# A change to a kernel

A Trainium2 kernel in Tile. Each change is traced through the code before it is run; then its result is given, and at the end why.

## The inputs

From the reference program:

~~~python
D_MODEL = 1024
BATCH = 1
SEQ = 2048
DEPTH = 1
DEC_BATCH = 1
DEC_SEQ = 64
PAST_LEN = 4096
CHUNK = 64
Q_BLOCK = 128
H_A = 4
DK_A = 64
DV_A = 2 * DK_A
W_A = H_A * DV_A
H_B = 4
DK_B = 128
DV_B = 128
W_B = H_B * DV_B
QK_A = H_A * 2 * DK_A
QK_B = H_B * DK_B
W_IN = 2 * QK_A + 2 * W_A + 2 * QK_B + 2 * W_B + 2 * D_MODEL
EPS = 1e-6
kernel_name = "hybrid_diffattn_retention_stream_step"
_drawn_inputs = setup_inputs
def setup_inputs(seed: int = 0) -> dict:
    key = jax.random.key(seed)
    ks = jax.random.split(key, 20)
    f32 = jnp.float32
    nrm = lambda k, shape: jax.random.normal(k, shape, f32)
    return {
        "x_prompt": nrm(ks[0], (BATCH, SEQ, D_MODEL)),
        "x_sample": nrm(ks[1], (DEC_BATCH, DEC_SEQ, D_MODEL)),
        "cache_k_diff": nrm(ks[2], (DEPTH, DEC_BATCH, PAST_LEN, H_A, 2, DK_A)),
        "cache_v_diff": nrm(ks[3], (DEPTH, DEC_BATCH, PAST_LEN, H_A, DV_A)),
        "state_ret": nrm(ks[4], (DEPTH, DEC_BATCH, H_B, DK_B, DV_B)),
        "norm_g": 1.0 + 0.02 * nrm(ks[5], (DEPTH, D_MODEL)),
        "w_in": nrm(ks[6], (DEPTH, D_MODEL, W_IN)) * D_MODEL ** -0.5,
        "b_gate": 0.01 * nrm(ks[7], (DEPTH, 2, D_MODEL)),
        "qn_g": 1.0 + 0.02 * nrm(ks[8], (DEPTH, DK_A)),
        "kn_g": 1.0 + 0.02 * nrm(ks[9], (DEPTH, DK_A)),
        "lam_q1": 0.1 * nrm(ks[10], (DEPTH, DK_A)),
        "lam_k1": 0.1 * nrm(ks[11], (DEPTH, DK_A)),
        "lam_q2": 0.1 * nrm(ks[12], (DEPTH, DK_A)),
        "lam_k2": 0.1 * nrm(ks[13], (DEPTH, DK_A)),
        "subln_g": 1.0 + 0.02 * nrm(ks[14], (DEPTH, DV_A)),
        "w_o_diff": nrm(ks[15], (DEPTH, W_A, D_MODEL)) * W_A ** -0.5,
        "w_o_ret": nrm(ks[16], (DEPTH, W_B, D_MODEL)) * W_B ** -0.5,
        "w_out": nrm(ks[17], (DEPTH, D_MODEL, D_MODEL)) * D_MODEL ** -0.5,
    }
def setup_inputs(seed=0):
    import zlib
    import numpy as np
    out = dict(_drawn_inputs(seed))
    spreads = {}
    factors = {'b_gate': 8.0, 'qn_g': 8.0, 'lam_q1': 8.0, 'lam_q2': 3.18, 'subln_g': 8.0}
    for name, (base, spread) in spreads.items():
        noise = np.random.default_rng([zlib.crc32(name.encode()), seed]).standard_normal(out[name].shape)
        drawn = base * np.exp(spread * noise) if base else spread * noise
        out[name] = __import__('jax').numpy.asarray(drawn.astype(out[name].dtype))
    for name, factor in factors.items():
        out[name] = (out[name] * factor).astype(out[name].dtype)
    return out
~~~

## The kernel

This version passes the check below. Parts that the changes do not touch are left out, as marked.

~~~python
from contextlib import ExitStack
import numpy as np
import concourse.bass as bass
import concourse.tile as tile
from concourse import mybir
F32 = mybir.dt.float32
F32R = mybir.dt.float32r
F16 = mybir.dt.float16
AF = mybir.ActivationFunctionType
ALU = mybir.AluOpType
AX = mybir.AxisListType
PSUM = bass.MemoryType.PSUM
POOLED = (0, 2, 4, 6)
T = 2048
NS = 64
TT = T + NS
D = 1024
KC = 8
# ... lines 19 to 23 left out
GW = 264
FARW = 1920
NEAR0 = 384
BUFS = {"thi": 1, "tlo": 2, "ev": 3, "q": 2, "K": 4, "V": 4, "ath": 2, "atl": 2,
        "ws": 3, "w": 12, "wx": 4, "r_o": 2, "r_sq": 2, "r_y": 1, "r_hi": 1, "r_lo": 1, "state": 1, "S": 12, "wz": 3, "qq": 1,
        "mm": 2, "s": 2, "at": 2, "pv": 1, "tp": 1,
        "oz": 7, "og": 8, "ga": 3, "gb": 3, "wst": 4, "mo": 4, "xr": 8, "cap": 6}
ROOM = {"K": 4, "V": 4}
# ... lines 32 to 37 stand in the diff
LAND = 2000.0
DMA_LAT = 2600.0
QUANT = 6
# ... lines 41 to 47 stand in the diff
                                       "L4 H6 X6 H7 X7 L5 L6 L7").split()]
EIGHTH = [("b11", 0, 0, "a", "mm", None, "s_p1"), ("t2", "S2", 0, "b", "s", None, "s_p6"),
          ("t3", 1, 0, "c", "tp", None, "s_p7"), ("b21", 0, 4, "a", None, "p1", "s_p2"),
          ("t1", "S1", 0, "d", "mm", None, "s_p5"), ("t4", 1, 4, "c", None, "u3", "s_p4"),
          ("b22", "S4", 0, "d", None, "c22", "s_p3")]
ENDING = EIGHTH[:4] + [("t4", 1, 4, "e", "at", None, "s_p4"), EIGHTH[4], ("b22", "S4", 0, "f", "pv", None, "s_p3")]
OPERANDS = [("b11", 0, 0), ("t2", 2, 1), ("t3", 0, 1), ("b21", 1, 0), ("t1", 2, 0), ("t4", 0, 0), ("b22", 1, 1)]
SEVEN = [("mm", "b11", None, "y_p1"), ("s", "t2", None, "y_p6"), ("at", "t1", None, "y_p5"),
         ("s", "t3", "u2", "y_p7"), ("mm", "b21", "s1", "y_p2"), ("s", "t4", "c1", "y_p4"),
         ("at", "b22", "c22", "y_p3")]
HALVES = [[(a, 0, 0), (b, 0, 1), (b, 1, 0), (a, 1, 1)] for a, b in ((0, 1), (1, 0))]
class Res:
    def __init__(self, n):
        self.free = [0.0] * n
class Span:
    def __init__(self, ap, start, n):
# ... lines 64 to 74 stand in the diff
            if t is None and a is not None:
                yield a, k
                a = None
            elif t is not None and a is None:
                a = k
    def place(self, sizes, now):
        got = []
        for n in sizes:
            k = -(-n // GRAIN)
            best = None
            for a, b in self.runs():
                for x in (a, b - k):
                    if b - a >= k:
                        cost = max(now, max(self.at[x:x + k])), b - a
                        if best is None or cost < best[0]:
                            best = cost, x
            if best is None:
                for a, k, w in got:
                    self.at[a:a + k] = w
                return None
            a = best[1]
# ... lines 96 to 102 stand in the diff
        self.turn += 1
class Task:
    def __init__(self, gen, prio, seq):
        self.gen, self.prio, self.seq, self.wake = gen, prio, seq, 0.0
class Hybrid:
    def __init__(self, tc, ins, outs):
        self.tc = tc
        self.nc = tc.nc
        self.i = ins
        self.o = outs
        self.pe = self.act = self.dve = self.pool = self.dma = 0.0
        self.tasks = []
        self.seq = 0
        self.res = {k: Res(n) for k, n in BUFS.items()}
        self.live = {"z": 0, "w": 0, "r": 0}
        self.done = set()
    def spawn(self, gen, prio, zone=None):
        if zone:
            gen = self.counted(gen, zone)
            self.live[zone] += 1
        self.seq += 1
        self.tasks.append(Task(gen, prio, self.seq))
# ... lines 125 to 143 left out
    def take(self, tag, k=1):
        r = self.res[tag]
        if len(r.free) < k:
            yield lambda: len(r.free) >= k
        r.free.sort()
        t = r.free[k - 1]
        del r.free[:k]
        if t > self.pe:
            yield t
    def grab(self, *sizes):
        ar = self.ar
        got = ar.place(sizes, self.pe)
        while got is None:
            turn = ar.turn
            yield lambda: ar.turn != turn
            got = ar.place(sizes, self.pe)
        spans, t = got
        if t > self.pe:
            yield t
        return spans if len(sizes) > 1 else spans[0]
    def fits(self, n):
        w = -(-n // GRAIN)
        run = 0
        for t in self.ar.at:
            run = run + 1 if t is not None and t <= self.pe else 0
            if run == w:
                return True
# ... lines 171 to 176 stand in the diff
        self.res[tag].free += [t] * k
    def P(self, cycles):
# ... lines 179 to 189 left out
    def ld(self, dst, src, nbytes=0):
        self.nc.sync.dma_start(dst, src)
        self.dma = max(self.dma, self.pe) + nbytes / 300.0
        return self.dma + DMA_LAT
# ... lines 194 to 199 stand in the diff
        return pool.tile(shape, dt, tag=tag, name=name or tag, bufs=BUFS[tag])
    def rows(self, pool, n):
        self.ar = Arena(pool.tile([128, n], F32, tag="row", name="row", bufs=1), n)
    def scratch(self):
        tc = self.tc
        self.qT = [tc.dram_tile([4, 128, TT], F32, name=f"qT{i}") for i in range(2)]
        self.kT = [tc.dram_tile([4, 128, TT], F32, name=f"kT{i}") for i in range(2)]
        self.vN = [tc.dram_tile([TT, 512], F32, name=f"vN{i}") for i in range(2)]
        self.vsN = tc.dram_tile([NS, 512], F32, name="vsN")
        self.vbN = tc.dram_tile([TT, 512], F32, name="vbN")
        self.qbT = tc.dram_tile([4, 128, TT], F32, name="qbT")
        self.kbT = tc.dram_tile([4, 128, TT], F32, name="kbT")
# ... lines 212 to 220 left out
    def consts(self):
        nc, i = self.nc, self.i
        cp = self.cp
        def c(name, shape, dt=F32):
            return cp.tile(shape, dt, tag=name, name=name)
# ... lines 226 to 297 left out
    def x_alloc(self, seg):
        xp = self.xp
        n = (512, 576)[seg]
        self.xh[seg] = xp.tile([128, KC, n], F32R, tag=f"xh{seg}", name=f"xh{seg}")
        self.xl[seg] = xp.tile([128, KC, n], F32R, tag=f"xl{seg}", name=f"xl{seg}")
# ... lines 303 to 310 left out
        for j, (src, r, seg, col) in enumerate(tiles):
# ... lines 312 to 342 left out
        st = self.sp.tile([128, 3], F32, tag="x_st", name="x_st")
# ... lines 344 to 351 left out
        t2 = self.A(1, 0, 40)
# ... lines 353 to 362 left out
    def x_stage(self):
        for p in range(4):
# ... lines 365 to 370 left out
            t0 = 1024 + 256 * p
# ... lines 372 to 377 left out
    def x_scaled(self):
# ... lines 379 to 382 left out
        rows = []
# ... lines 384 to 419 left out
    def x_split(self):
        nc = self.nc
        for p in range(4):
            seg, col = p // 2, 256 * (p % 2)
# ... lines 424 to 434 left out
            for k in range(2):
                for c in range(0, 4, 2):
                    ks = slice(4 * k + c, 4 * k + c + 2)
                    hi = self.xh[seg][:, ks, col:col + 256]
                    lo = self.xl[seg][:, ks, col:col + 256]
# ... lines 440 to 467 left out
    def norm_sums(self, j):
        nc = self.nc
        xt, jk, gn, t, tg, r, seg, col, left = self.xin[j]
        st = self.sp.tile([128, 3], F32, tag="x_st", name="x_st")
# ... lines 472 to 487 left out
        ss, ms, y, t, t2 = self.xin[j][9:]
# ... lines 489 to 493 left out
    def norm_scale(self, j):
        xt, jk, gn, tx, tg, r, seg, col, left, ss, ms, y, t, t2 = self.xin[j]
        for k, g in enumerate(gn):
            sl = slice(512 * k, 512 * k + 512)
# ... lines 498 to 501 left out
    def x_tile(self, j):
        nc = self.nc
        xt, t, r, seg, col = self.xq[j]
        self.until(t)
        for q in range(2):
# ... lines 507 to 515 left out
            hi = self.xh[seg][:, 4 * q:4 * q + 4, col:col + r]
            lo = self.xl[seg][:, 4 * q:4 * q + 4, col:col + r]
# ... lines 518 to 527 left out
        self.xt_ready.append(t2)
    def w_load(self):
        for half in range(2):
            for c0, wide in self.order[half]:
                if half == 0 and not wide:
                    yield from self.sum_load(c0)
                    continue
                for q in range(8 if wide else 4):
# ... lines 536 to 538 left out
                    if self.wloads == 8:
                        yield lambda: len(self.xt_ready) > 4
                    yield from self.take(tag)
                    pool = {"ws": self.wp, "ev": self.ep, "tlo": self.ep}.get(tag, self.ap)
                    if wide:
                        st = self.sb(pool, [128, 512], tag, "ws")
                        src = self.i["w_in"][0, 128 * q:128 * q + 128, c0:c0 + 512]
                    else:
                        st = self.sb(pool, [128, 2, 256], tag)
                        src = self.i["w_in"][0, 256 * q:256 * q + 256, c0:c0 + 256] \
                            .rearrange("(c p) n -> p c n", p=128)
                    t = self.ld(st, src, 1 << 18)
                    self.wst.append((st, t, tag))
                    self.wloads += 1
                    yield self.pe
    def w_room(self, wide, nw, q):
        if not wide:
            tags, pool, shape = ("w", "w"), self.wp, [128, 2, 256]
# ... lines 557 to 563 stand in the diff
            self.wroom = [self.sb(pool, shape, tag, n, F32R) for tag, n in zip(tags, ("wh", "wl"))]
        elif u == 0:
            for tag in tags:
                yield from self.take(tag)
            self.wroom = [self.sb(pool, shape, tag, n, F32R) for tag, n in zip(tags, ("wh", "wl"))]
        if not wide:
            return self.wroom, tags
        return [w[:, u] for w in self.wroom], tags if u == shape[1] - 1 else ()
    def either(self, n, *tags):
        f = [self.res[tag].free for tag in tags]
        if max(len(k) for k in f) < n:
            yield lambda: max(len(k) for k in f) >= n
# ... lines 576 to 584 stand in the diff
            if self.pieces[0] is None:
                self.pieces.pop(0)
                yield from self.sum_prep()
# ... lines 588 to 590 left out
    def sum_load(self, c0):
        w = self.i["w_in"][0]
        for i, (tag, pool) in enumerate((("ws", self.wp), ("wz", self.ap))):
# ... lines 594 to 600 left out
    def sum_prep(self):
# ... lines 602 to 604 left out
        lo, up = cols = slice(0, 128), slice(128, 256)
        raw = []
# ... lines 607 to 619 left out
        for k, (name, j, c) in enumerate(OPERANDS):
# ... lines 621 to 632 left out
            done = []
# ... lines 634 to 640 left out
        for (cs, src), t in zip(parts, done):
# ... lines 642 to 673 left out
        self.S[k] = [[self.sb(self.ap, [128, 2, 512], "S", f"{k}{n}", F32R) for _ in range(2)] for n in "hl"]
    def x_sums(self):
# ... lines 676 to 716 left out
        done = []
# ... lines 718 to 726 left out
    def strassen(self, dst, d0, scale=None, grouped=True, last=False):
# ... lines 728 to 732 left out
        for name, src, c0, b, tag, after, fin in (ENDING if last else EIGHTH):
# ... lines 734 to 789 left out
    def s_p2(self, q, ps, tag, t, dst, d0, scale, grouped):
        yield from self.take("ev")
        ev = self.sb(self.ep, [128, 512], "ev")
# ... lines 793 to 809 left out
    def s_out(self, ps, add, t, scale):
        yield from self.take("ev")
        ev = self.sb(self.ep, [128, 512], "ev")
        yield t
        return ev, self.scaled(ev, ps, add, scale, t)
    def s_p5(self, q, ps, tag, t, dst, d0, scale, grouped):
        yield lambda: "u3" in q
        ev, t = yield from self.s_out(ps, q["c"], max(t, q["u3"]), scale)
# ... lines 818 to 825 left out
    def s_p4(self, q, ps, tag, t, dst, d0, scale, grouped):
        yield lambda: "u3" in q
        ev, t = yield from self.s_out(ps, q["c" if q["last"] else "b"], max(t, q["u3"]), scale)
# ... lines 829 to 834 left out
    def s_p3(self, q, ps, tag, t, dst, d0, scale, grouped):
        yield lambda: "c21" in q and (not q["last"] or "u5" in q)
        ev, t = yield from self.s_out(ps, q["b"], max(t, q.get("u5", q["u2"])), scale)
# ... lines 838 to 841 left out
    def w_piece(self, wait):
        wide, nw, q = self.pieces.pop(0)
        n = self.npiece = self.npiece + 1
        yield lambda: len(self.wst) > 0
        st, t, tag = self.wst.pop(0)
# ... lines 847 to 875 left out
    def mm_group(self, ps, n, us, wsl, x, wfirst, last, between=None):
        nc = self.nc
        seg, xsl = x
# ... lines 879 to 901 left out
    def opening(self, fin):
# ... lines 903 to 961 left out
        for j in range(1, 9):
# ... lines 963 to 974 left out
            src, r, seg, col = tiles[j]
# ... lines 976 to 982 left out
    def natural(self, half, fin, fresh=False, wide=False, late=False):
        if fresh and wide:
            yield from self.opening(fin)
            return
        us = []
        tiles = self.xtiles(half)
        per, n = (1, 512) if wide else (2, 256)
        order = [*range(0, len(tiles), per)]
        if late:
            order = order[4:] + order[:4]
        for j0 in order:
            group = tiles[j0:j0 + per]
            yield from self.take("mm")
            ps = self.psum("mm")
            for u, (src, r, seg, col) in enumerate(group):
                if fresh:
                    yield lambda: len(self.xt_ready) > j0 + u
                    yield self.xt_ready[j0 + u]
                self.both = ps[:, :n]
                yield from self.mm_group(ps[:r, n * u:n * u + n], n, us, slice(0, n),
                                         (seg, slice(col, col + r)), False,
                                         j0 == order[-1] and u == len(group) - 1)
                if u < len(group) - 1:
                    yield self.pe
            t0 = 1024 * half + 128 * j0 if j0 < 8 else T
            self.spawn_fin(fin, ps, r, n * len(group), len(group), t0)
            if late and j0 == len(tiles) - 1:
                self.seg1_read = self.pe + LAT
                self.give("V", max(self.seg1_read, self.st(self.xkeep, self.xs.bitcast(F32), 1 << 19)))
            yield self.pe
    def spawn_fin(self, fin, ps, r, n, nu, t0):
        t = self.pe + LAT
        done = fin(ps[:r, :n], r, nu, t0, t) if r == 128 else self.halves(ps[:, :n], n, t, fin, t0)
        self.spawn(done, 0, "w")
    def halves(self, ps, n, t, fin, t0):
        yield from self.take("ev")
        up = self.sb(self.ep, [128, 512], "ev", "up")[:, :n]
# ... lines 1020 to 1023 left out
        yield from self.take("tlo")
        dn = self.sb(self.ep, [128, 512], "tlo", "dn")[0:64, :n]
        t = self.ld(dn, up[64:128], 256 * n)
        yield t + 2000
        self.nc.vector.tensor_add(up[0:64], up[0:64], dn)
# ... lines 1029 to 1038 stand in the diff
        ep = self.ep
        hs = slice(2 * g, 2 * g + nh)
        def fin(ps, r, nu, t0, t, bank="mm"):
            n, ng, rt = 128 * nh * nu, 2 * nh * nu, r * nu
            yield from self.take("ev")
            yield from self.take("tlo")
            raw = self.sb(ep, [128, 512], "ev", "raw")[:r, :n]
            sq = self.sb(ep, [128, 512], "tlo", "sq")[:r, :n]
            ms = self.sp.tile([128, 8], F32, tag="ms", name="ms")[:r, :ng]
            raw3 = raw.rearrange("p (g d) -> p g d", d=64)
            nc.scalar.activation(sq, ps, AF.Square)
            t1 = self.A(n, t)
            if which == "q":
                nc.scalar.copy(raw, ps)
# ... lines 1053 to 1059 left out
            nc.vector.tensor_reduce(ms, sq.rearrange("p (g d) -> p g d", d=64),
                                    axis=AX.X, op=ALU.add)
            t = self.V(n, t1)
            self.give("tlo", t)
# ... lines 1064 to 1092 left out
            hi = self.sb(ep, [128, 512], "thi", dt=F32R)[:, :nh * rt]
            lo = self.sb(ep, [128, 512], "tlo", dt=F32R)[:, :nh * rt]
# ... lines 1095 to 1107 left out
            for d, s, tag, w in zip(dst, (hi, lo), ("thi", "tlo"), (t1, t2)):
                if w > self.pe:
                    yield w
                self.give(tag, self.st(d[hs, :, t0:t0 + rt].rearrange("h p t -> p h t"),
                                       s.bitcast(F32).rearrange("p (h t) -> p h t", h=nh), nh * nu << 16))
            if t0 == T:
                self.fresh.add(which)
        return fin
    def fin_va(self, g, nh=2):
        nc = self.nc
        ep = self.ep
        hs = slice(2 * g, 2 * g + nh)
        def fin(ps, r, nu, t0, t, bank="mm"):
            n, rt = 128 * nh * nu, r * nu
            yield from self.take("ev")
            yield from self.take("thi")
            yield from self.take("tlo")
            raw = self.sb(ep, [128, 512], "ev", "raw")[:r, :n]
            hi = self.sb(ep, [128, 512], "thi", dt=F32R)[:r, :n]
            lo = self.sb(ep, [128, 512], "tlo", dt=F32R)[:r, :n]
            nc.scalar.copy(hi, ps)
            t1 = self.A(n, t)
            nc.scalar.copy(raw, ps)
            t2 = self.A(n, t)
            nc.vector.tensor_sub(lo, ps, hi.bitcast(F32))
            t3 = self.V(n, t1)
            self.give(bank, max(t2, t3))
            if t0 < T:
                dst = self.o["v_prompt"][0, 0, t0:t0 + rt, hs]
            else:
# ... lines 1138 to 1151 stand in the diff
    def fin_vb(self, g=0, nh=4):
        nc = self.nc
        ep = self.ep
        def fin(ps, r, nu, t0, t, bank="mm"):
            n, rt = 128 * nh * nu, r * nu
            yield from self.take("ev")
            raw = self.sb(ep, [128, 512], "ev", "raw")[:r, :n]
            nc.scalar.copy(raw, ps)
            t = self.A(n, t)
            self.give(bank, t)
            yield t
            self.give("ev", self.rows_out(self.vbN[t0:t0 + rt, 256 * g:256 * g + 128 * nh], raw, nu, nh << 16))
        return fin
    def transposed(self, half, dst, d0, scale=None, grouped=True):
        us = []
        groups = [(0, 0, 512), (1, 0, 256), (1, 256, 320)]
        for ct in range(2):
            for k, (seg, col, n) in enumerate(groups):
                yield from self.take("mm")
                ps = self.psum("mm")[:, :n]
                last = ct == 1 and k == len(groups) - 1
                yield from self.mm_group(ps, n, us, slice(128 * ct, 128 * ct + 128),
                                         (seg, slice(col, col + n)), True, last)
                t0 = 1024 * half + 512 * seg + col
                self.spawn(self.fin_t(ps, n, dst[d0 + ct], t0, scale, grouped, self.pe + LAT), 0, "w")
                yield self.pe
    def fin_t(self, ps, n, dst, t0, scale, grouped, t):
        nc = self.nc
        yield from self.take("ev")
        ev = self.sb(self.ep, [128, 512], "ev")[:, :n]
        if scale is None:
            nc.scalar.copy(ev, ps)
        else:
            nc.scalar.mul(ev, ps, scale)
        t = self.A(n, t)
        self.give("mm", t)
        yield t
        self.give("ev", self.put(dst, ev, t0, n, grouped))
# ... lines 1190 to 1198 stand in the diff
        if npr:
            t = self.st(d3[:, g0:g0 + npr // 256, 0:256],
                        ev[:, :npr].rearrange("p (g c) -> p g c", c=256), 512 * npr)
        if n > npr:
            t = self.st(d3[:, :, 256:GW], ev[:, npr:n].rearrange("p (g c) -> p g c", c=8), 1 << 17)
        return t
    def rms_room(self, n):
        if self.ap is self.first:
            spans = yield from self.grab(256, 256, 256)
            yield from self.take("ath")
            yield from self.take("atl")
            o, sq, y = (p[:, :n] for p in spans)
            hi, lo = (self.sb(self.ap, [128, 512], k, None, F32R)[:, :n] for k in ("ath", "atl"))
            def leave(k, t):
                if k in ("r_hi", "r_lo"):
                    self.give({"r_hi": "ath", "r_lo": "atl"}[k], t)
                else:
                    self.drop(spans[("r_o", "r_sq", "r_y").index(k)], t)
        else:
# ... lines 1218 to 1220 left out
            hi, lo = (self.sb(self.tp_, [128, 256], k, None, F32R)[:, :n] for k in ("r_hi", "r_lo"))
            leave = self.give
        return o, sq, y, hi, lo, leave
    def rms_t(self, ps, n, gain, t, tag, eb=None):
        nc = self.nc
        o, sq, y, hi, lo, leave = yield from self.rms_room(n)
        nc.scalar.copy(o, ps)
        t2 = self.A(n, t)
# ... lines 1229 to 1244 left out
        nc.tensor.matmul(mb, self.ones_r, hi, start=True, stop=False)
        nc.tensor.matmul(mb, self.ones_r, lo, start=False, stop=True)
# ... lines 1247 to 1261 left out
        if eb is None:
            nc.vector.scalar_tensor_tensor(out=sq, in0=mb, scalar=EPS, in1=sq, op0=ALU.add, op1=ALU.mult)
# ... lines 1264 to 1267 left out
        nc.vector.tensor_scalar(sq, sq, -0.5, 1.5, op0=ALU.mult, op1=ALU.add)
# ... lines 1269 to 1274 left out
        t = self.V(n + 70, t)
        leave("r_sq", t)
# ... lines 1277 to 1282 stand in the diff
        self.dnear = ap.tile([128, 512], F32, tag="dnear", name="dnear", bufs=1)
        self.ld(self.dnear, self.i["c_dnear"], 1 << 18)
        self.far = False
    def load_head(self, half, h):
        ap = self.ap
        nu = half + 1
        ks = [[None] * nu for _ in range(2)]
        vs = [[None] * nu for _ in range(2)]
        tk = tv = 0
        for u in range(nu):
            usl = slice(1024 * u, 1024 * u + 1024)
            for c in range(2):
# ... lines 1295 to 1297 left out
                    o = 64 * (j ^ c)
                    tk = self.ld(k[o:o + 64].bitcast(F32), self.kT[j][h, 64 * c:64 * c + 64, usl], 1 << 18)
# ... lines 1300 to 1307 stand in the diff
            for j in range(2):
                yield from self.take("V")
                v = self.sb(ap, [128, 8, 128], "V", dt=F32R)
                tv = self.ld(v.bitcast(F32), self.vN[j][usl, 128 * h:128 * h + 128]
                             .rearrange("(t p) e -> p t e", p=128), 1 << 19)
                vs[j][u] = v
        self.heads.append((ks, vs, tk, tv))
    def load_q(self, h, p):
        t0 = 256 * p
        yield from self.take("q")
        q = self.sb(self.ap, [128, 4, 256], "q", dt=F32R)
        for j in range(2):
            qj = self.qT[j][h, :, t0:t0 + 256].rearrange("(c d) t -> d c t", c=2)
            for o in (0, 64):
                t = self.ld(q[o:o + 64, 2 * j:2 * j + 2].bitcast(F32), qj, 1 << 17)
        self.qs.append((q, t))
    def q_loader(self, half):
# ... lines 1325 to 1331 stand in the diff
        k = f"kqv{h // 2}{half}"
        yield lambda: k in self.done
# ... lines 1334 to 1340 left out
    def chunks(self, nk):
        n = nk // 128
        if n <= 4:
            return [(0, nk)]
        if n > 8:
            m = [(0, 512), (512, 512)]
            return m + [(1024 + a, b) for a, b in self.chunks(nk - 1024)]
        last = 4 if n != 5 else 3
        return [(0, nk - 128 * last), (nk - 128 * last, 128 * last)]
    def attn_head(self, half, h):
        yield lambda: len(self.heads) > 0
        ks, vs, tk, tv = self.heads.pop(0)
        yield tk
        for p in range(4 * half, 4 * half + 4):
# ... lines 1355 to 1357 left out
            pair = {"n": 0, "rows": [None, None], "e": [None, None], "t": 0.0}
# ... lines 1359 to 1363 left out
    def qk_block(self, h, p, b, ks, q, pair):
        nc = self.nc
        sp = self.sp
        nk = 256 * p + 128 * b + 128
        qb = nk - 128
# ... lines 1369 to 1375 stand in the diff
                ps = self.psum(bank)[:, :n]
                q1s = q[:, c, 128 * b:128 * b + 128]
# ... lines 1378 to 1388 left out
                nc.vector.tensor_tensor_reduce(
                    out=row[:, k0:k0 + n], in0=ps, in1=tab,
                    scale=-SLOPES[h], scalar=3.0e38, op0=ALU.add, op1=ALU.min,
# ... lines 1392 to 1402 left out
            st.append((row, mx, t))
        self.spawn(self.softmax(st, nk, b, pair), 1, "z")
        yield self.pe
    def softmax(self, st, nk, b, pair):
        nc = self.nc
# ... lines 1408 to 1414 stand in the diff
            if t > self.pe:
                yield t
            for k, sl in enumerate(parts):
                u = row[:, sl]
                nc.scalar.activation(u, u, AF.Exp, bias=mx, scale=-1.0, accum_out=lp[:, k:k + 1])
                t = self.A(sl.stop - sl.start, t, 122)
# ... lines 1421 to 1432 left out
        e = sp.tile([128, 1], F32, tag="a_e", name="a_e", bufs=8)
# ... lines 1434 to 1437 left out
        for sl in parts:
            u0, u1 = (row[:, sl] for row in rows)
            n = sl.stop - sl.start
# ... lines 1441 to 1447 stand in the diff
        pair["t"] = max(pair["t"], t2)
        pair["n"] += 1
    def at_pv(self, h, p, vs, tv, pair, last_pair):
# ... lines 1451 to 1453 left out
        arows = pair["rows"]
# ... lines 1455 to 1459 left out
        done = [0.0]
        def mms(segs, ah, al, t2):
            if t2 > self.pe:
                yield t2
            for kt, s0, n in segs:
# ... lines 1465 to 1469 left out
                for _ in range(3):
                    done[0] = self.P(256)
            self.give("ath", done[0])
            self.give("atl", done[0])
            yield self.pe
        todo = None
        for kp in range(nkt // 2):
            yield from self.take("at")
            at = self.psum("at")
            last = kp == nkt // 2 - 1
            w = 0
            segs = []
            for kt in (2 * kp, 2 * kp + 1):
                s0 = w
                for b in range(2):
                    if last and b == 0 and kt == nkt - 1:
                        continue
                    src = arows[b][:, 128 * kt:128 * kt + 128]
                    nc.tensor.transpose(at[:, w:w + 128], src, self.ident)
                    t = self.P(256)
# ... lines 1490 to 1496 stand in the diff
            yield from self.take("ath")
            yield from self.take("atl")
            ah = self.sb(ap, [128, 512], "ath", dt=F32R)
            al = self.sb(ap, [128, 512], "atl", dt=F32R)
            nc.scalar.copy(ah[:, :w], at[:, :w])
            t1 = self.A(w, t)
            nc.vector.tensor_sub(al[:, :w], at[:, :w], ah[:, :w].bitcast(F32))
            t2 = self.V(w, t1)
            self.give("at", t2)
# ... lines 1506 to 1515 left out
        o, leave = yield from self.rms_t(pv, 256, self.gsub, t, "pv", eb)
        leave("r_o", self.put(self.oaT[h], o, 256 * p, 256, True))
    def sample_attn(self):
        nc = self.nc
        ap, sp = self.ap, self.sp
        held = oall, tails, self.kat, self.vat = yield from self.grab(512, 256, 1024, 1024)
# ... lines 1522 to 1632 left out
        o, leave = yield from self.rms_t(fp, 256, self.gsub, t, "pv")
# ... lines 1634 to 1692 left out
    def sample_pv(self, h, units, tail, tt, te, lp, oall, moved):
        nc = self.nc
        ap, sp = self.ap, self.sp
        lo, up = slice(0, 64), slice(64, 128)
# ... lines 1697 to 1730 left out
        done = [0.0]
# ... lines 1732 to 1744 left out
        for m in range(5):
# ... lines 1746 to 1748 left out
            at = self.psum("at")
            for k in range(nt):
                src = units[m // 2][:, (m % 2) * 512 + 128 * k:(m % 2) * 512 + 128 * k + 128] if m < 4 else tt
# ... lines 1752 to 1792 left out
    def ret_block(self, k, t0, r, first):
# ... lines 1794 to 1799 left out
        vb = vx[:r, 0:512]
# ... lines 1801 to 1841 left out
        state = self.state
# ... lines 1843 to 1854 left out
        else:
            for h in range(4):
                sl = slice(128 * h, 128 * h + 128)
# ... lines 1858 to 1869 left out
        t2 = self.A(512, to)
# ... lines 1871 to 1886 left out
        res = qk[:, 0:4 * r]
# ... lines 1888 to 1926 left out
        self.state = held.ap
# ... lines 1928 to 1936 left out
        self.state, self.t_state = kept
# ... lines 1938 to 1953 left out
        sl = slice(256 * q, 256 * q + 256)
# ... lines 1955 to 1971 left out
        for ct in range(4):
# ... lines 1973 to 2011 left out
        for name, row, col in (("b22", 512, 512), ("b12", 0, 512)):
# ... lines 2013 to 2022 left out
    def out_prep(self):
# ... lines 2024 to 2029 left out
        for g in range(8):
            gsl = slice(GW * g, GW * g + GW)
# ... lines 2032 to 2106 left out
    def m_tile(self, g, br, ct, second, og):
# ... lines 2108 to 2113 left out
        for kt in range(4):
            kp, u = divmod(kt, 2)
# ... lines 2116 to 2144 left out
        a, t2 = self.gm.pop(ct)
# ... lines 2146 to 2204 left out
    def x_rest(self):
        for g in range(8):
# ... lines 2207 to 2209 left out
            for a in range(2):
                for n in range(2):
                    x = self.sb(self.z5, [128, 512], "xr")
                    t0 = 256 * g + 128 * a
# ... lines 2214 to 2217 left out
    def y_quad(self, g):
        nc = self.nc
        q = {"g": g}
        for k, (bank, b, need, done) in enumerate(SEVEN):
            first = need is None
# ... lines 2223 to 2291 left out
        nc.vector.tensor_add(c1, q["at"], c1)
# ... lines 2293 to 2316 left out
    def y_out(self, q, a, n, t):
        yield t
        t0 = 256 * q["g"] + 128 * a
# ... lines 2320 to 2338 left out
        for nh in range(2):
# ... lines 2340 to 2359 left out
        t2 = self.V(512, t)
# ... lines 2361 to 2364 left out
        t2 = self.ld(yt[0:64], yt[64:128], 1 << 17)
# ... lines 2366 to 2371 left out
    def out_stream(self):
        self.spawn(self.gate_prep(), 0)
        self.spawn(self.load_wout(), 2)
        yield lambda: self.wo is not None
        for g in range(8):
            ogs = [[], []]
            for k, (br, half, second) in enumerate(HALVES[g % 2]):
# ... lines 2379 to 2382 left out
        self.z3x.close()
        self.z5 = self.es.enter_context(self.tc.tile_pool(name="p3y", bufs=1, side="right"))
# ... lines 2385 to 2395 left out
            yield from self.y_quad(g)
    def w_stream(self):
# ... lines 2398 to 2418 stand in the diff
            return self.transposed(half, dst, d0, sc, grouped)
        for base, dst, n, sc in ((qb, self.qbT, 2, None), (kb, self.kbT, 2, KB_SCALE)):
            for g in range(n):
                seq.append((base + 256 * g, lambda half, dst=dst, g=g, sc=sc:
                            unit(half, dst, 2 * g, sc, False, False)))
        seq.append((None, "ret"))
        for base, dst, n in ((za, self.zaT, 2), (zb, self.zbT, 2), (ga, self.gaT, 4), (gb, self.gbT, 4)):
            for g in range(n):
# ... lines 2427 to 2433 stand in the diff
        for half in range(2):
            for c0, wide in self.order[half]:
                self.pieces += [None] if half == 0 and not wide else [(wide, nw, q) for q in range(8 if wide else 4)]
                nw += wide
# ... lines 2438 to 2446 left out
        for half in range(2):
            for k, (c0, f, *_) in enumerate(seqs[half]):
# ... lines 2449 to 2454 left out
                if half == 0 and k == len(seqs[0]) - 1:
                    self.done.add("half0")
                    self.marks["half0"] = self.pe
                if half == 0 and k == len(seqs[0]) - 4:
                    self.xt_ready = []
# ... lines 2460 to 2462 left out
        self.z2.close()
        self.z4 = self.es.enter_context(self.tc.tile_pool(name="p3b", bufs=1))
        self.msf = self.z4.tile([128, 8, 64], F32, tag="msf", name="msf")
        self.spawn(self.out_stream(), 8)
    def mark(self, name):
        yield lambda: True
        self.done.add(name)
        self.marks[name] = self.pe
    def attn_zone(self):
        yield lambda: "half0" in self.done and self.live["r"] == 0 and len(self.xt_ready) == 8
        yield self.marks["half0"]
        self.za.close()
        self.ap = self.z1.enter_context(self.tc.tile_pool(name="att", bufs=4, side="right"))
        BUFS.update(ROOM)
        for k, n in ROOM.items():
            self.res[k] = Res(n)
# ... lines 2479 to 2484 stand in the diff
        self.n_spv = 0
        yield from self.sample_attn()
# ... lines 2487 to 2489 left out
        for half in range(2):
            yield lambda: f"kqv0{half}" in self.done
            self.heads, self.qs = [], []
# ... lines 2493 to 2497 left out
        self.z1.close()
        self.z3 = self.es.enter_context(self.tc.tile_pool(name="p3a", bufs=1, side="right"))
        self.z3x = ExitStack()
        self.z3w = self.z3x.enter_context(self.tc.tile_pool(name="p3w", bufs=1, side="right"))
        self.ogs = {(g, br, kp): [] for g in range(8) for br in range(2) for kp in range(2)}
        self.oput = 0
        self.wo = [[], []]
        self.spawn(self.out_prep(), 1)
    def run(self):
        tc, nc = self.tc, self.nc
        es = self.es = ExitStack()
        self.scratch()
        self.cp = es.enter_context(tc.tile_pool(name="cp", bufs=1))
        self.pp = es.enter_context(tc.tile_pool(name="pp", bufs=2, space=PSUM))
        self.sp = es.enter_context(tc.tile_pool(name="small", bufs=6))
        z1 = self.z1 = ExitStack()
        z2 = self.z2 = ExitStack()
        self.za = ExitStack()
        self.ap = self.tp_ = self.first = self.za.enter_context(tc.tile_pool(name="first", bufs=1, side="right"))
        BUFS.update(FIRST)
        self.rows(self.ap, EARLY)
        self.ep = z2.enter_context(tc.tile_pool(name="evac", bufs=2))
        self.wp = z2.enter_context(tc.tile_pool(name="wts", bufs=2))
        self.xp = z2.enter_context(tc.tile_pool(name="xT", bufs=1))
        nc.scalar.preload_act_table_set("natural_log_exp_and_others")
# ... lines 2523 to 2529 stand in the diff
        self.msn = 0.0
        self.nbank = 0
# ... lines 2532 to 2539 left out
        with tc.manual_schedule(engines=MANUAL(ET)):
            self.ident = self.cp.tile([128, 128], F32, tag="ident", name="ident")
            self.xt_ready = []
# ... lines 2543 to 2553 left out
        es.close()
def MANUAL(ET):
# ... lines 2556 to 2563 stand in the diff
    c["c_fold"] = np.tile(np.eye(64), (2, 2)).astype(np.float32)
    q = np.arange(128)[:, None]
    jf = np.arange(FARW)[None, :] - FARW
# ... lines 2567 to 2586 left out
_OUTS = [("y_prompt", (1, T, D)), ("y_sample", (1, NS, D)), ("k_prompt", (1, 1, T, 4, 2, 64)),
         ("v_prompt", (1, 1, T, 4, 128)), ("ret_prompt", (1, 1, 4, 128, 128)),
         ("k_sample", (1, 1, NS, 4, 2, 64)), ("v_sample", (1, 1, NS, 4, 128)),
         ("ret_sample", (1, 1, 4, 128, 128))]
def kernel(**inputs):
# ... lines 2592 to 2600 left out
    for n, a in given.items():
        arrays[f"in_{n}_dram"] = a
        ins[n] = nc.dram_tensor(f"in_{n}_dram", a.shape, mybir.dt.from_np(a.dtype), kind="ExternalInput").ap()
    for n, shape in _OUTS:
        outs[n] = nc.dram_tensor(f"out_{n}_dram", shape, F32, kind="ExternalOutput").ap()
# ... lines 2606 to 2609 left out
~~~

## The check

Each version is built for the chip and then run in the instruction-level simulator with its race detector on. The run must end, and the outputs must be finite and agree with the reference within bounds. A version can fail by a data race, a semaphore race, a deadlock, NaN or inf, wrong values, a read of memory that it has not written, or a refusal by the build. The simulator fills memory that was never written with NaN and refuses most reads of bytes that still belong to an earlier tile. Tile gives a tile its slot at its first write; tiles of one tag take their slots in the order in which the code first writes them, while other ready work may be reordered; a deadlock over slots is found when the kernel is built. The race detector takes semaphore waits and drains, with what follows from them, as order. Queue order serves between TensorE's matmuls and transposes, except in the row-tile case below; on another engine it does not order a compute instruction's write after an earlier compute instruction's read, whatever the distance. It also counts as data races, when nothing orders them, two engines on one PSUM bank and 32-partition quadrant, reads included; two matmuls from different row tiles of one tiling mode into one bank and quadrant; and two Pool instructions in which different Q7 cores both read or both write the same 16 partitions, the cores being counted from each operand's start partition. A wait on an engine's compute instruction covers its earlier compute instructions. Most reads of SBUF or PSUM bytes last written under another tensor's name are refused, padding included.

## Change 1, to the kernel above

~~~diff
--- before.py
+++ after.py
@@ -32,6 +32,7 @@
 FIRST = {"V": 2}
 BUFS.update(FIRST)
 LAT = 250.0
+ISSUE = 100.0
 SLACK = 400.0
 PACE = 700.0
 LATE = 1000.0
@@ -41,7 +42,8 @@
 CALM = 18000.0
 GRAIN = 64
 EARLY = 7104
-LATER = 12032
+LATER = 9984
+MORE = 2048
 XFLY = 3
 STAGE = ["ws", "ws", "ws", "wz", "wz", "wz", "tlo", "ev"]
 OPENING = [(k[0], int(k[1])) for k in ("H0 H1 W1 X0 X1 L0 L1 W1 H2 X2 H3 X3 H4 X4 L2 T1 H5 X5 L3 "
@@ -64,11 +66,30 @@
         self.ap, self.start, self.n = ap, start, n
     def __getitem__(self, k):
         return self.ap[k]
+class Row:
+    def __init__(self, *spans):
+        self.spans = spans
+        self.n = sum(p.n for p in spans)
+    def piece(self, lo, hi):
+        for p in self.spans:
+            if hi <= p.n:
+                return p, lo, hi
+            lo, hi = lo - p.n, hi - p.n
+    def __getitem__(self, k):
+        p, lo, hi = self.piece(k[1].start, k[1].stop)
+        return p[k[0], lo:hi]
 class Arena:
     def __init__(self, tile, n):
-        self.tile = tile
+        self.tile = [(0, tile)]
         self.at = [0.0] * (n // GRAIN)
         self.turn = 0
+    def add(self, tile, n, t):
+        self.tile.append((len(self.at) + 1, tile))
+        self.at += [None] + [t] * (n // GRAIN)
+        self.turn += 1
+    def part(self, a, n):
+        a0, tile = [k for k in self.tile if k[0] <= a][-1]
+        return tile[:, (a - a0) * GRAIN:(a - a0) * GRAIN + n]
     def runs(self):
         a = None
         for k, t in enumerate(self.at + [None]):
@@ -96,7 +117,7 @@
             got.append((a, k, self.at[a:a + k]))
             self.at[a:a + k] = [None] * k
         t = max(max(w) for a, k, w in got)
-        return [Span(self.tile[:, a * GRAIN:a * GRAIN + n], a, n) for (a, k, w), n in zip(got, sizes)], t
+        return [Span(self.part(a, n), a, n) for (a, k, w), n in zip(got, sizes)], t
     def drop(self, span, t, lo, hi):
         a, b = span.start + lo // GRAIN, span.start + -(-hi // GRAIN)
         self.at[a:b] = [t] * (b - a)
@@ -171,6 +192,9 @@
         return False
     def drop(self, span, t, lo=0, hi=None):
         self.ar.drop(span, t, lo, span.n if hi is None else hi)
+    def leave(self, row, t, lo, hi):
+        p, lo, hi = row.piece(lo, hi)
+        self.drop(p, t, lo, hi)
     def has(self, *tags):
         return all(self.res[t].free for t in tags)
     def give(self, tag, t, k=1):
@@ -194,6 +218,10 @@
     def st(self, dst, src, nbytes=0):
         self.nc.sync.dma_start(dst, src)
         return self.pe + nbytes / 150.0 + DMA_LAT
+    def st_act(self, dst, src, nbytes=0):
+        self.nc.scalar.dma_start(dst, src)
+        self.act = max(self.act, self.pe) + ISSUE
+        return self.act + nbytes / 150.0 + DMA_LAT
     def psum(self, tag):
         return self.pp.tile([128, 512], F32, tag=tag, name=tag, bufs=BUFS[tag])
     def sb(self, pool, shape, tag, name=None, dt=F32):
@@ -557,7 +585,7 @@
         elif nw in (0, 2):
             tags, pool, shape = ("S", "S"), self.ap, [128, 2, 512]
         else:
-            tag, pool = yield from self.w_pair()
+            tag, pool = yield from self.w_pair(nw)
             tags, shape = (tag, tag), [128, 1, 512]
         u = q % 2 if shape[1:] == [2, 512] else 0
         if u == 0 and shape[1] == 1:
@@ -576,9 +604,14 @@
         tag = tags[min((sorted(k)[n - 1], i) for i, k in enumerate(f) if len(k) >= n)[1]]
         yield from self.take(tag, n)
         return tag
-    def w_pair(self):
+    def w_pair(self, nw=0):
+        if nw >= 4 and not self.spare:
+            yield lambda: self.spare or len(self.res["w"].free) >= 2
+        if nw >= 4 and not self.spare:
+            yield from self.take("w", 2)
+            return "w", self.wp
         tag = yield from self.either(2, "w", "wx")
-        return tag, self.wp if tag == "w" else self.first
+        return tag, self.wp if tag == "w" else self.spare or self.first
     def w_split(self):
         yield lambda: self.opened
         while self.pieces:
@@ -1029,10 +1062,11 @@
         t = self.V(n, t)
         self.give("tlo", t)
         yield from fin(up[0:64], 64, 1, t0, t, "ev")
-    def rows_out(self, dst, src, nu, nbytes):
+    def rows_out(self, dst, src, nu, nbytes, st=None):
+        st = st or self.st
         if nu == 1:
-            return self.st(dst, src, nbytes)
-        return self.st(dst.rearrange("(u p) n -> p u n", u=nu), src.rearrange("p (u n) -> p u n", u=nu),
+            return st(dst, src, nbytes)
+        return st(dst.rearrange("(u p) n -> p u n", u=nu), src.rearrange("p (u n) -> p u n", u=nu),
                        nu * nbytes)
     def fin_qk(self, which, g, nh=2):
         nc = self.nc
@@ -1138,14 +1172,15 @@
                 dst = self.o["v_sample"][0, 0, :, hs]
             yield t1
             gsl = slice(256 * g, 256 * g + 128 * nh)
-            self.give("thi", self.rows_out(self.vN[0][t0:t0 + rt, gsl], hi.bitcast(F32), nu, nh << 16))
+            st = self.st_act if 1024 <= t0 < T else self.st
+            self.give("thi", self.rows_out(self.vN[0][t0:t0 + rt, gsl], hi.bitcast(F32), nu, nh << 16, st))
             yield t2
-            td = self.rows_out(dst.rearrange("t h e -> t (h e)"), raw, nu, nh << 16)
+            td = self.rows_out(dst.rearrange("t h e -> t (h e)"), raw, nu, nh << 16, st)
             if t0 == T:
                 td = self.st(self.vsN[:, gsl], raw, 1 << 16)
             self.give("ev", td)
             yield t3
-            self.give("tlo", self.rows_out(self.vN[1][t0:t0 + rt, gsl], lo.bitcast(F32), nu, nh << 16))
+            self.give("tlo", self.rows_out(self.vN[1][t0:t0 + rt, gsl], lo.bitcast(F32), nu, nh << 16, st))
             if t0 == T:
                 self.fresh.add("v")
         return fin
@@ -1190,9 +1225,10 @@
     def put(self, dst, ev, t0, n, grouped):
         npr = n - n % 256
         if not grouped:
-            t = self.st(dst[:, t0:t0 + npr], ev[:, :npr], 512 * npr)
+            st = self.st_act if t0 >= 1024 else self.st
+            t = st(dst[:, t0:t0 + npr], ev[:, :npr], 512 * npr)
             if n > npr:
-                t = self.st(dst[:, T:TT], ev[:, npr:n], 1 << 16)
+                t = st(dst[:, T:TT], ev[:, npr:n], 1 << 16)
             return t
         d3 = dst.rearrange("p (g c) -> p g c", c=GW)
         g0 = t0 // 256
@@ -1277,6 +1313,12 @@
         leave("r_y", t)
         yield t
         return o, leave
+    def more_rows(self):
+        yield lambda: "nat1" in self.done and len(self.res["wx"].free) == 4
+        yield max(self.res["wx"].free)
+        self.zs.close()
+        pool = self.z1.enter_context(self.tc.tile_pool(name="att2", bufs=1, side="right"))
+        self.ar.add(pool.tile([128, MORE], F32, tag="row2", name="row", bufs=1), MORE, self.pe)
     def attn_tables(self):
         ap = self.ap
         self.dfar = ap.tile([128, FARW], F16, tag="dfar", name="dfar", bufs=1)
@@ -1300,8 +1342,10 @@
                 ks[c][u] = k
         if not self.far:
             self.far = True
-            for p in range(2):
-                yield from self.load_q(0, p)
+            yield from self.load_q(0, 0)
+            yield self.pe + 3000
+            yield from self.load_q(0, 1)
+            yield self.pe + 2000
             self.ld(self.dfar, self.i["c_dfar"], 1 << 19)
         for u in range(nu):
             usl = slice(1024 * u, 1024 * u + 1024)
@@ -1325,7 +1369,7 @@
         for h in range(4):
             yield from self.head_in(half, h)
             for p in range(4 * half, 4 * half + 4):
-                yield lambda: self.far
+                yield lambda: len(self.heads) > 0 or h or half
                 if half or h or p > 1:
                     yield from self.load_q(h, p)
     def head_in(self, half, h):
@@ -1369,7 +1413,7 @@
         ch = self.chunks(nk)
         st = []
         for c in range(2):
-            row = yield from self.grab(nk)
+            row = Row(*(yield from self.grab(1024, nk - 1024))) if nk > 1280 else Row((yield from self.grab(nk)))
             accs = sp.tile([128, 8], F32, tag="a_acc", name="a_acc")
             for ci, (k0, n) in enumerate(ch):
                 bank = yield from self.either(1, "s", "tp")
@@ -1408,7 +1452,7 @@
         sp = self.sp
         ls = []
         rows = [row for row, mx, t in st]
-        half = nk if nk <= 1280 else (nk // 256) * 128
+        half = nk if nk <= 1280 else 1024
         parts = [slice(0, nk)] if half == nk else [slice(0, half), slice(half, nk)]
         for row, mx, t in st:
             lp = sp.tile([128, 2], F32, tag="a_lp", name="a_lp")
@@ -1441,7 +1485,7 @@
             nc.vector.scalar_tensor_tensor(out=u0, in0=u1, scalar=w[:, 0:1], in1=u0,
                                            op0=ALU.mult, op1=ALU.add)
             t2 = self.V(n + 110, t)
-            self.drop(rows[1], t2, sl.start, sl.stop)
+            self.leave(rows[1], t2, sl.start, sl.stop)
             yield self.dve - PACE
         pair["e"][b] = e
         pair["rows"][b] = rows[0]
@@ -1490,7 +1534,8 @@
                     w += 128
                 segs.append((kt, s0, w - s0))
             for row in arows:
-                self.drop(row, t, 256 * kp, min(256 * kp + 256, row.n))
+                if 256 * kp < row.n:
+                    self.leave(row, t, 256 * kp, min(256 * kp + 256, row.n))
             if todo is not None and not self.has("ath", "atl"):
                 yield from mms(*todo)
                 todo = None
@@ -2398,21 +2443,19 @@
         self.wq = []
         qa, ka, va, za, qb, kb, vb, zb, ga, gb = range(0, 5120, 512)
         gb = 5120
-        fva = [(va + 256 * g, lambda half, g=g, f=f: self.natural(half, self.fin_va(g), f))
-               for g in range(2) for f in (True, False)]
-        fva, fva0 = fva[1::2], fva[0]
-        fk = [(ka + 256 * g, lambda half, g=g: self.natural(half, self.fin_qk("k", g))) for g in range(2)]
-        fq = [(qa + 256 * g, lambda half, g=g: self.natural(half, self.fin_qk("q", g))) for g in range(2)]
         m0, m1 = (None, "kqv0"), (None, "kqv1")
         self.S, self.sunits, self.sraw, self.seg1_read, self.summed = {}, [], [], None, False
         self.formed = False
         wva = (va, lambda half: self.natural(half, self.fin_va(0, 4), True, True), True)
         wk = (ka, lambda half: self.natural(half, self.fin_qk("k", 0, 4), False, True), True)
         wq = (qa, lambda half: self.natural(half, self.fin_qk("q", 0, 4), False, True), True)
-        first = ([wva, wk, wq, m0, m1], ORD(fva0, fva, fk, fq, m0, m1))
+        wide = [(va, lambda half: self.natural(half, self.fin_va(0, 4), False, True), True),
+                (ka, lambda half: self.natural(half, self.fin_qk("k", 0, 4), False, True), True),
+                (qa, lambda half: self.natural(half, self.fin_qk("q", 0, 4), False, True), True)]
+        first = [wva, wk, wq, m0, m1]
         seq = []
         early = [(vb, lambda half: self.natural(half, self.fin_vb(), False, True, True), True)]
-        later = [(vb + 256 * g, lambda half, g=g: self.natural(half, self.fin_vb(g, 2))) for g in range(2)]
+        later = [(vb, lambda half: self.natural(half, self.fin_vb(), False, True), True)]
         def unit(half, dst, d0, sc, grouped, last):
             if half == 0:
                 return self.strassen(dst, d0, sc, grouped, last)
@@ -2427,7 +2470,7 @@
                 fin = base == gb and g == n - 1
                 seq.append((base + 256 * g, lambda half, dst=dst, g=g, fin=fin:
                             unit(half, dst, 2 * g, None, True, fin)))
-        seqs = [first[0] + early + seq, first[1] + later + seq]
+        seqs = [first + early + seq, [seq[0], wide[0], wide[1], seq[1], wide[2], m0, m1, seq[2], *later, (None, "nat"), *seq[3:]]]
         self.order = [[(c[0], len(c) > 2) for c in q if c[0] is not None] for q in seqs]
         self.xh, self.xl = [None, None], [None, None]
         self.pieces, nw = [], 0
@@ -2479,6 +2522,10 @@
         self.rows(self.ap, LATER)
         self.state = (yield from self.grab(512)).ap
         self.tp_ = self.z1.enter_context(self.tc.tile_pool(name="tmp", bufs=1, side="right"))
+        self.zs = ExitStack()
+        self.spare = self.zs.enter_context(self.tc.tile_pool(name="spare", bufs=1, side="right"))
+        self.res["wx"] = Res(4)
+        self.spawn(self.more_rows(), 0, "z")
         self.attn_tables()
     def z_stream(self):
         yield lambda: len(self.fresh) == 3
@@ -2523,7 +2570,7 @@
         self.t_state = 0.0
         self.fresh = set()
         self.staged = {}
-        self.state = self.wo = None
+        self.state = self.wo = self.spare = None
         self.marks = {}
         self.xscaled = []
         self.gts = {}
@@ -2556,8 +2603,6 @@
     return {ET.PE, ET.Activation, ET.DVE}
 TLS = False
 RETS = 2
-def ORD(va0, va, k, q, m0, m1):
-    return [va0, k[0], q[0], m0, va[1], k[1], q[1], m1]
 def const_arrays():
     c = {}
     c["c_ident"] = np.eye(128, dtype=np.float32)
~~~

### Trace

1. The diff, in order.
- `ISSUE` is added. `LATER` goes from 12032 to 9984 and `MORE` = 2048 is added.
- `Row` joins one or two spans. `Arena` keeps a list of tiles with `add` and `part`.
- `leave` drops part of a `Row`. `st_act` issues stores on the ACT queue.
- `w_room`/`w_pair` can draw tag `wx` from a `spare` pool when `nw >= 4`.
- `rows_out`, `fin_va` and `put` choose the store queue.
- `more_rows` closes `spare` and opens `att2`.
- `load_head` spaces the first q loads. `q_loader` has a new waiting condition.
- `qk_block`, `softmax` and `at_pv` use `Row`.
- `w_stream` makes half 1's va/ka/qa/vb wide and puts `seq[0]` first. `ORD` goes.
- `attn_zone` and `run` set `spare`.

2. Space. 12032 words are 48128 bytes per partition. Now 9984 words (39936) plus either four `wx` tiles of 512 words (8192) or `row2` of 2048 words (8192) give 48128 again. The right side stacks att, tmp, spare. `self.zs.close()` runs before `att2` is entered, so the two never coexist, and the total is unchanged.

3. Does the arena ever hand out a span across the two tiles? `add` appends at `len(self.at) + 1` = 157 with a `None` at index 156. `runs` ends a run at `None`, and `part` picks the last base not above `a`. The separator closes this.

4. Can a `Row` slice cross 1024? It splits only for nk > 1280. nk = 1408: `chunks` gives (0,512), (512,512), (1024,384). nk = 2048: two more chunks of 512 follow. `half` is now 1024, the transposes step by 128 and the drops by 256. The last drop of a 1408 row is 1280..1408, which `piece` maps to 256..384 of the second span. nk = 1280 stays one span. No printed slice straddles the boundary.

5. Weight slots. A wide unit holds 8 pieces × 2 = 16 tiles, against 12 `w` + 4 `wx`. Half 1's wide units have nw = 4..7. Before `spare` exists they use `w`, six pairs at most, then wait on `self.spare or len(self.res["w"].free) >= 2`. `spare` comes from `attn_zone`, whose printed wait names half 0, `live["r"]` and `xt_ready`, nothing of a half-1 weight. Pairs stay even in both tags. `Res(4)` replaces the old list after half 0, when half 0's wide units are finished. `more_rows` waits for `nat1` and all four slots, so no wide piece draws on `spare` after the close.

6. ACT stores. `nc.scalar.dma_start` is a plain store on an HWDGE issuer, and the Trainium skill's DMA page allows ACT for it. Sources are SBUF, destinations DRAM. Each is issued after the copy or subtraction it stores, and Tile supplies the semaphores to later loads from `vN` or `qbT`.

7. Half 1's order. Formerly the first unit was `fva0` with `fresh` true, so `natural` waited on `len(self.xt_ready) > j0 + u`. Now `seq[0]` runs `transposed`, printed whole, with no such wait. Are half 1's x columns issued first? With `ENDING`, two products follow the last seg-1 product, which leaves some time. The stream's per-unit lines and the body of `mm_group` are left out, so any gate there cannot be seen. A stale read, giving wrong values, is possible but not certain.

8. `q_loader`. The old line was `yield lambda: self.far`, a flag that stays true once set. The new one is `yield lambda: len(self.heads) > 0 or h or half`. For h = 0, half = 0 this depends on a list that shrinks: `attn_head` does `self.heads.pop(0)` before its p loop.

9. Run by hand for half 0, head 0.
- `load_head` takes both `q` slots (`"q": 2`) for p = 0 and 1, then appends head 0, so `heads` has length 1.
- `q_loader` may pass p = 0 and p = 1 while the length is 1, since those trips load nothing.
- At p = 2, if it gets there before the pop, it passes and calls `load_q(0, 2)`. That stops at `take("q")` until a slot is returned.
- A slot returns only after `attn_head` has used q for p = 0, which is after `self.heads.pop(0)`. The length is then 0.
- `load_q(0, 2)` completes. At p = 3 the test is `0 > 0 or 0 or 0`, which is false.

10. Can anything append to `heads` then? The only printed append is at the end of `load_head`. Head 1 is reached through `head_in(0, 1)`, which the printed `q_loader` calls only after head 0's p loop. `attn_head` at p = 3 needs the q of p = 3, which only this loader supplies. If `attn_head` popped before the p = 2 test, the stop merely comes one trip earlier. The rest of `head_in` and the lines that start the loader are left out, and a second caller would have to be there to refill the list. `self.heads, self.qs = [], []` is set at each half, so nothing loaded earlier remains.

11. Does the old flag show that the loop relied on it? `self.far = True` never reverts before this, so p = 2 and 3 passed at once. The new test turns a one-time event into a state that the consumer erases. For h ≥ 1 or half 1 it is true and harmless.

12. Weighing. The cycle in steps 9 and 10 follows on every schedule that the printed lines allow: loader at p = 3 waits for a head, the head's loader comes after p = 3, and attention waits for q at p = 3. It stops the generators while the kernel is built, before any value is compared, so it ranks ahead of the missing x wait of step 7. Space, rows and weight slots hold. The forecast is a deadlock, with doubt left by the omitted part of `head_in`.

Verdict before the run: it deadlocks (chance of passing: 36 in 100).

### Result

The version read memory that it had not written, or went out of bounds.

~~~text
RuntimeError: Attempt to read data for sbuf tensor xh1_6086 (id: 940) accessed memory that's potentially conflicting with
  - xh1_117 (line 329, 
~~~

## Trying a fix

Step 7 found this fault. The message, cut after `xh1_117 (line 329,`, says that a read of `xh1_6086` met bytes still held by `xh1_117`. A repair must give the unit now first, `seq[0]` in `transposed`, the `xt_ready` wait that `fva0` supplied.

~~~diff
--- before.py
+++ after.py
@@ -1198,9 +1198,13 @@
             self.give("ev", self.rows_out(self.vbN[t0:t0 + rt, 256 * g:256 * g + 128 * nh], raw, nu, nh << 16))
         return fin
-    def transposed(self, half, dst, d0, scale=None, grouped=True):
+    def transposed(self, half, dst, d0, scale=None, grouped=True, fresh=False):
         us = []
         groups = [(0, 0, 512), (1, 0, 256), (1, 256, 320)]
         for ct in range(2):
             for k, (seg, col, n) in enumerate(groups):
+                if fresh and ct == 0:
+                    need = (4, 8)[seg]
+                    yield lambda: len(self.xt_ready) >= need
+                    yield max(self.xt_ready[:need])
                 yield from self.take("mm")
                 ps = self.psum("mm")[:, :n]
@@ -2471,5 +2475,6 @@
                 seq.append((base + 256 * g, lambda half, dst=dst, g=g, fin=fin:
                             unit(half, dst, 2 * g, None, True, fin)))
-        seqs = [first + early + seq, [seq[0], wide[0], wide[1], seq[1], wide[2], m0, m1, seq[2], *later, (None, "nat"), *seq[3:]]]
+        qb0 = (qb, lambda half: self.transposed(half, self.qbT, 0, None, False, True))
+        seqs = [first + early + seq, [qb0, wide[0], wide[1], seq[1], wide[2], m0, m1, seq[2], *later, (None, "nat"), *seq[3:]]]
         self.order = [[(c[0], len(c) > 2) for c in q if c[0] is not None] for q in seqs]
         self.xh, self.xl = [None, None], [None, None]
~~~

The first unit of half 1 now waits for four x tiles before segment 0 and all eight before segment 1, so its reads follow the new writes in the code. Later units follow it. No slot is held during the wait and no space is added. The 64 sample columns, 512 to 576, are likely filled in left-out lines; if that comes after the eighth entry, a stale read could remain. Chance of passing: 74 in 100.

The patched version passed the check.

The run confirms that the `xt_ready` wait in the first unit of half 1 suffices in the simulator; the patched version was not run on a chip. The patch cures the fault and keeps the change. It asks slightly more order than needed: columns 0 to 256 of segment 1 wait for eight tiles where six hold them, if the entries come in the column order of `x_split`, whose appends are left out. The message names only `xh1`, so it does not show whether the wait before segment 0 was needed. The wait does not name the 64 sample columns; their fill is left out, as the forecast guessed, and only the run shows that it came in time. The forecast's "No slot is held during the wait" is true of the `mm` slot alone: by the use of `us` and `last`, the unit's weight tiles still have their slots at the wait before segment 1. The run did not deadlock over them.

## Why change 1 failed

The rule comes from the check's terms: most reads of bytes last written under another tensor's name are refused. Tile can order a read only after writes that the code has already issued, so the reader must be issued after the new tile's writes. Before the change, `yield lambda: len(self.xt_ready) > j0 + u` in `natural`, run by `fva0`, ensured this for half 1.

By the code, a chip would also be harmed: a read traced before its writer has nothing to wait for, and multiplies what `xh1_117` left there (not run).

The trace in hindsight. Step 7 reached the cause, then set it aside as "possible but not certain" and called it wrong values. The check's terms make such a read a refusal. The printed `self.xt_ready = []` near the end of half 0, with the lost `fresh` gate as the only printed wait on it in half 1's units, pointed to a dropped guard.

Steps 9 and 10 drew the `q_loader` cycle and step 12 claimed it "on every schedule that the printed lines allow", although step 10 itself said `head_in` was partly unseen. The failing version was built and stopped only at a read in the simulator, and the patched version passed with `q_loader` untouched. That deadlock, which step 12 places in the build, therefore does not occur; the lines that show why are not printed. Step 11 describes the two tests correctly, since `attn_head` does pop the list; only the deadlock drawn from it falls. The space sum of step 2 and the counts of step 5 hold.

To carry over. When units are reordered, check whether the unit that used to come first carried the readiness wait for a newly allocated tile, and whether the new first unit has it or other order stands in for it. A removed wait seen in the code deserves more weight than a cycle that depends on unprinted lines, though unprinted lines may replace the wait too.
